# A change to a kernel

A Trainium2 kernel in Tile. Each change is traced through the code before it is run; then its result is given, and at the end why.

## The inputs

From the reference program:

~~~python
D_MODEL = 1024
BATCH = 1
SEQ = 512
DEPTH = 1
CHUNK = 64
Q_BLOCK = 128
DA_HEADS = 4
DA_HEAD_DIM = 64
DA_WIDTH = DA_HEADS * 2 * DA_HEAD_DIM
SB_HEADS = 8
SB_HEAD_DIM = 64
SB_WIDTH = SB_HEADS * SB_HEAD_DIM
MIX_WIDTH = DA_WIDTH + SB_WIDTH
IN_WIDTH = 3 * DA_WIDTH + 3 * SB_WIDTH
REL_BUCKETS = 32
REL_MAX_DIST = 128
N_GROUPS = 4
EXPERTS_PER_GROUP = 8
N_EXPERTS = N_GROUPS * EXPERTS_PER_GROUP
TOP_K = 2
EXPERT_HIDDEN = 512
MOE_BLOCK = 256
EPS = 1e-6
CTX_LEN = 256
GRID_W = 64
FOURIER_GROUPS = 4
FOURIER_GROUP_DIM = 128
FOURIER_WIDTH = FOURIER_GROUPS * FOURIER_GROUP_DIM
MLA_HEADS = 8
QK_NOPE_DIM = 64
QK_ROPE_DIM = 32
V_HEAD_DIM = 64
Q_LORA_RANK = 256
KV_LORA_RANK = 128
MIX_WIDTH_2 = FOURIER_WIDTH + MLA_HEADS * V_HEAD_DIM
KV_COL = FOURIER_WIDTH + Q_LORA_RANK
IN_WIDTH_2 = FOURIER_WIDTH + Q_LORA_RANK + KV_LORA_RANK + QK_ROPE_DIM
D_FF = -(-8 * D_MODEL // (3 * 256)) * 256
ROPE_BASE = 10000.0
NORM_EPS = 1e-6
_drawn_inputs = setup_inputs
def setup_inputs(seed=0):
    out = dict(first_inputs(seed))
    for name, value in second_inputs(seed + 1).items():
        if name != "x":
            out[name + "_2"] = value
    return out
def setup_inputs(seed=0):
    import zlib
    import numpy as np
    out = dict(_drawn_inputs(seed))
    spreads = {}
    factors = {'qn_g': 2.677,
     'kn_g': 3.153,
     'lam_q1': 62.068,
     'sb_out_g': 2.824,
     'b_router_g': 53.608,
     'b_router_e': 6.544,
     'ctx_2': 3.155,
     'g_q_a_2': 8.0,
     'g_kv_a_2': 2.978,
     'lam_k2': 2.77,
     'subln_g': 4.071,
     'g_ffn': 2.86,
     'b_ada_2': 3.83,
     'g_post_mix_2': 4.877,
     'g_pre_ffn_2': 3.261,
     'g_post_ffn_2': 4.54}
    for name, (base, spread) in spreads.items():
        noise = np.random.default_rng([zlib.crc32(name.encode()), seed]).standard_normal(out[name].shape)
        drawn = base * np.exp(spread * noise) if base else spread * noise
        out[name] = __import__('jax').numpy.asarray(drawn.astype(out[name].dtype))
    for name, factor in factors.items():
        out[name] = (out[name] * factor).astype(out[name].dtype)
    return out
~~~

## The kernel

This version passes the check below. Parts that the changes do not touch are left out, as marked.

~~~python
import collections
import contextlib
import itertools
import math
import numpy as np
import concourse.bass as bass
from concourse import mybir
F32 = mybir.dt.float32
F32R = mybir.dt.float32r
BF16 = mybir.dt.bfloat16
I32 = mybir.dt.int32
AF = mybir.ActivationFunctionType
# ... lines 13 to 16 left out
P = 128
S = 512
D = 1024
NT = S // P
KD = D // P
EPS = 1e-6
NEG = -1e30
def constants():
# ... lines 25 to 31 left out
    tok = np.arange(S)
    f = np.float32(10000.0) ** (-np.arange(8, dtype=np.float32) / np.float32(8))
    ang = np.stack([(tok // 64)[:, None].astype(np.float32) * f, (tok % 64)[:, None].astype(np.float32) * f], 1)
    rope = np.stack([np.cos(ang), np.sin(ang)], 1)
    c["rope"] = np.ascontiguousarray(rope.reshape(NT, P, 32).transpose(1, 0, 2)).astype(np.float32)
    a = 2 * np.pi / S * (np.outer(np.arange(S), np.arange(256)) % S)
# ... lines 38 to 42 left out
    c["iota"] = np.arange(S, dtype=np.float32)[None, :]
# ... lines 44 to 57 left out
def packed(I):
    c = constants()
    f = lambda a: np.asarray(a).reshape(-1)
    rows = np.zeros((P, P), np.float32)
    r = 0
    for nm, k in ROWS:
        rows[r:r + k] = f(I[nm]).reshape(k, -1) if f(I[nm]).size == k * P else np.tile(f(I[nm]), 2)
        r += k
    sq = c.pop("sq")
    c["sq"] = np.concatenate([sq[:, :P], rows, sq[:, P:]], axis=1)
# ... lines 68 to 71 left out
    c["flat"] = np.concatenate([f(c.pop("iota")), f(I["b_router_g"]), f(I["b_router_e"])])[None]
# ... lines 73 to 75 left out
_INS = ['x', 'w_in', 'w_o', 'w1', 'w3', 'w2', 'ctx_2', 'w_ada_2', 'w_in_2', 'w_q_b_2', 'w_kv_b_2', 'w_fourier_2',
# ... lines 77 to 80 left out
class K:
    def __init__(self, tc, I, out, upto=9):
        self.tc, self.nc, self.I, self.out = tc, tc.nc, I, out
        self.n = 0
        self.upto = upto
        with (
            tc.tile_pool(name="const", bufs=1) as cp,
            tc.tile_pool(name="keep", bufs=1) as kp,
            tc.tile_pool(name="sm", bufs=4) as sm,
            tc.tile_pool(name="dram", bufs=1, space=DRAM) as dp,
        ):
            self.cp, self.kp, self.sm, self.dp = cp, kp, sm, dp
            pool = lambda nm, bufs=1: tc.tile_pool(name=nm, bufs=bufs, reuse_waits="tile")
            with tc.tile_pool(name="xgp", bufs=2) as self.xp, contextlib.ExitStack() as banks:
                banks.enter_context(self.banks())
                with (pool("wsp", 3) as self.sp, tc.tile_pool(name="wst", bufs=NW) as self.wp,
                      tc.tile_pool(name="p1", bufs=1) as p1):
# ... lines 98 to 111 left out
    def banks(self):
        tc = self.tc
        with (
            tc.tile_pool(name=self.name("acc"), bufs=4, space=PSUM, reuse_waits="tile") as self.pa,
            tc.tile_pool(name=self.name("ps"), bufs=3, space=PSUM, reuse_waits="tile") as self.pq,
            tc.tile_pool(name=self.name("po"), bufs=1, space=PSUM, reuse_waits="tile") as self.po,
        ):
            yield
    def name(self, s):
        self.n += 1
        return f"{s}_{self.n}"
    def psum(self):
        t = self.pq.tile([P, 512], F32, tag="ps", name=self.name("ps"))
        return t
# ... lines 126 to 133 stand in the diff
        return tuple(self.kp.tile([P, 4, S], F32R, tag=f"{b}{i}", name=self.name(f"{b}{i}")) for b in ("hi", "lo"))
    def both(self):
        return self.picker([self.half(0), self.half(1)])
    @staticmethod
    def picker(hs):
        return lambda k, s=slice(None): tuple(b[:, k % 4, s] for b in hs[k // 4])
    def xg(self, dt=F32):
        return self.xp.tile([P, 4, 512], dt, tag="xg", name=self.name("xg"))
    def slot(self, dt=F32):
        return self.wp2.tile([P, 2048], dt, tag="w", name=self.name("w"))
    def expert(self, ws, tiles=None):
        out = []
        for i in range(2):
            out.append([])
# ... lines 148 to 159 stand in the diff
        return self.wp.tile([P, 4096], F32, tag="w", name=self.name("w"))
    def chunk(self, src):
        w = self.big()
        k, n = src.shape[1], src.shape[2]
        v = w[:, :k * n].rearrange("p (k n) -> p k n", k=k)
        self.nc.sync.dma_start(v, src)
        return v
    def split(self, src, gain=None, dst=None, eng=None):
        nc = self.nc
        m, n = src.shape
        if dst is None:
            dst = [self.sp.tile([P, 512], F32R, tag=f"w{b}", name=self.name(f"w{b}"))[:m, :n] for b in ("hi", "lo")]
        if gain is not None:
            self.split_to(*dst, src, gain)
            return dst
        hi, lo = dst
        nc.scalar.activation(hi, src, AF.Copy)
        (eng or nc.vector).tensor_tensor(lo, src, hi.bitcast(F32), ALU.subtract)
        return hi, lo
    def mm3(self, out, a, b, first, last):
# ... lines 180 to 182 left out
        mm(out, a[1], b[0], start=False, stop=last)
    def rsqrt(self, ss, scale, n):
        m = self.sm.tile([P, 16], F32, tag="rs_m", name=self.name("rs_m"))[:, :n]
        y = self.sm.tile([P, 16], F32, tag="rs_y", name=self.name("rs_y"))[:, :n]
        t = self.sm.tile([P, 16], F32, tag="rs_t", name=self.name("rs_t"))[:, :n]
# ... lines 188 to 190 left out
    def rsqrt1(self, scale, s0, s1=None):
        v = self.nc.vector
        m = self.sm.tile([P, 1], F32, tag="r1_m", name=self.name("r1_m"))
        y = self.sm.tile([P, 1], F32, tag="r1_y", name=self.name("r1_y"))
        t = self.sm.tile([P, 1], F32, tag="r1_t", name=self.name("r1_t"))
# ... lines 196 to 199 left out
    def newton(self, m, y, t):
        v = self.nc.vector
        v.tensor_scalar(y.bitcast(I32), m.bitcast(I32), -0.5, 1597463007.0 - 2.0 ** 22 - 2.0 ** 30, ALU.mult, ALU.add)
        for _ in range(3):
# ... lines 204 to 211 left out
        nc, I, cp = self.nc, self.I, self.cp
# ... lines 213 to 229 left out
        ps = self.psum()
# ... lines 231 to 239 left out
        nc, I, cp = self.nc, self.I, self.cp
# ... lines 241 to 254 left out
    def norm_rows(self, src, sq):
        nc = self.nc
        nt = src.shape[1]
        ss = self.sm.tile([P, 16], F32, tag="ss", name=self.name("ss"))
        for t in range(nt):
            nc.scalar.activation(sq[:, :D], src[:, t, :], AF.Square, accum_out=ss[:, t:t + 1])
        return self.rsqrt(ss[:, :nt], 1.0 / D, nt)
    def split_to(self, hi, lo, src, gain):
        nc = self.nc
        nc.scalar.activation(hi, src, AF.Identity, scale=gain)
        nc.vector.scalar_tensor_tensor(lo, src, gain, hi.bitcast(F32), ALU.mult, ALU.subtract)
    def phase1(self, p1):
        nc, I, tc = self.nc, self.I, self.tc
        v, sc, te, gp = nc.vector, nc.scalar, nc.tensor, nc.gpsimd
        T = lambda shape, nm, dt=F32, bufs=1: p1.tile(shape, dt, tag=nm, bufs=bufs, name=self.name(nm))
# ... lines 270 to 273 left out
        parts = [[self.xg(F32R) for _ in range(2)], [T([P, 4, S], nm, F32R) for nm in ("daq", "dak")]]
        gain = lambda k: self.cv("g_attn", k)
        def columns(t):
            for i in range(2):
# ... lines 278 to 280 left out
                hi, lo = (b[:, :, t * P:(t + 1) * P] for b in halves[i])
                pv = ps.rearrange("p (j q) -> p j q", j=4)
                sc.activation(hi, pv, AF.Copy)
                v.tensor_tensor(lo, pv, hi.bitcast(F32), ALU.subtract)
        columns(0)
        ac = [self.accum() for _ in range(NT)]
        for t in range(NT):
            s = slice(t * P, (t + 1) * P)
            for k in range(KD):
                wb = [b[k // 4][:, k % 4, :] for b in parts]
                if t == 0:
                    self.split(w[:, k, :], gain(k), wb)
# ... lines 293 to 295 left out
        ss = self.sm.tile([P, 16], F32, tag="ss", name=self.name("ss"))
        for t in range(NT):
            for i in range(2):
                sc.activation(T([P, S], "nsq", bufs=2), self.xin[:, t, i * S:(i + 1) * S], AF.Square,
# ... lines 300 to 304 left out
        for i, f in enumerate((0.125, -0.125)):
            v.tensor_scalar(rq[:, i, :], rx, f, None, ALU.mult)
        dav = [T([P, S], f"dav{t}") for t in range(NT)]
# ... lines 308 to 314 left out
        ps, ps2 = self.psum(), self.psum()
# ... lines 316 to 322 left out
        bias = T([P, 4, S], "bias")
        a = sk[:, :512]
        for i in range(4):
            nc.sync.dma_start(bias[32 * i:32 * i + 32],
                              bass.AP(a.tensor, a.offset + 127 - 32 * i, [[639, 32], [640 * 32, 4], [1, S]]))
# ... lines 328 to 340 left out
        rrow = T([P, S], "wt", bufs=3)
        ps = self.psum()
        for t in range(NT):
            te.matmul(ps[:, t * P:(t + 1) * P], rx[:, t:t + 1].to_broadcast([P, P]), self.ident, start=True, stop=True)
        sc.activation(rrow, ps, AF.Copy)
        halves = [slice(64 * a, 64 * a + 64) for a in range(2)]
        sbq = self.kp.tile([P, 4, 2, S], F32R, tag="x", name="sbq")
        sbk = [[T([P, S], f"sb{'qk'[a]}{j}", F32R) for a in range(2)] for j in range(4)]
        klo = self.xg(F32R)
        sbv = self.xg()
        sbv = [sbv[:, t, :] for t in range(NT)]
        daq = T([P, 4, S], "daq")
        dak = T([P, 4, S], "dak")
        def proj_cols(c, dst, lo, twice):
            w = self.chunk(win[:, :, c * 512:(c + 1) * 512])
            ac = [self.accum() for _ in range(4)]
            for k in range(KD):
                wh, wl = self.split(w[:, k, :], gain(k))
                for j in range(4):
                    s = slice(j * P, (j + 1) * P)
                    self.mm3(ac[j], (wh[:, s], wl[:, s]), hx(k), k == 0, k == KD - 1)
                yield
            for j in range(4):
                t = ac[j]
                if twice:
                    t = T([P, S], "g", bufs=3)
                    v.tensor_tensor(t, ac[j], rrow, ALU.mult)
                his = [b[r] for b, r in zip(dst[j], halves)]
                for r, hi in zip(halves, his):
                    sc.activation(hi, t[r], AF.Copy)
                for r, hi in zip(halves, his):
                    v.tensor_tensor(lo[j][r], t[r], hi.bitcast(F32), ALU.subtract)
                for a in range(2):
                    o = halves[1 - a]
                    gp.dma_start(dst[j][a][o], (dst[j][a] if twice else lo[j])[halves[a]])
        def proj_rows(c, done):
            w = self.chunk(win[:, :, c * 512:(c + 1) * 512])
            ac = [self.accum() for _ in range(4)]
            for k in range(KD):
                wb = self.split(w[:, k, :], gain(k))
                for t in range(NT):
                    s = slice(t * P, (t + 1) * P)
# ... lines 383 to 385 left out
                yield
# ... lines 387 to 453 left out
        def attention(kinds, fill):
            turns = [(f, t, j) for f in kinds for t in range(4) for j in range(4)]
            todo = collections.defaultdict(list)
# ... lines 457 to 511 left out
        def da_front(t, h):
# ... lines 513 to 530 left out
            if h == 0:
                nr.append(self.sm.tile([P, 4], F32, tag="nr", name=self.name("nr")))
# ... lines 533 to 556 left out
        def out_split(n):
# ... lines 558 to 562 left out
            for k in range(4):
                src = self.wo_raw[:, k, n * 512:n * 512 + 512]
                hi, lo = (b[:, k, :] for b in self.wos[n])
# ... lines 566 to 575 left out
        def gate():
# ... lines 577 to 582 left out
        nc, I = self.nc, self.I
        v, sc, te, gp = nc.vector, nc.scalar, nc.tensor, nc.gpsimd
# ... lines 585 to 595 left out
    def ada_chunk(self, T, cs, wa, c):
        nc, I = self.nc, self.I
        v, sc, te, gp = nc.vector, nc.scalar, nc.tensor, nc.gpsimd
        ba = self.cols[:, self.col["b_ada_2"]:self.col["b_ada_2"] + 48]
        w = self.chunk(wa[:, :, c * 512:(c + 1) * 512])
        ps = self.accum()
# ... lines 602 to 605 left out
        ev = self.hid()
        sc.activation(ev, ps, AF.Copy)
        cs = slice(c * 512, c * 512 + 512)
        for i in range(2 if c < 4 else 1):
            nc.scalar.dma_start(self.adr[:, i, cs], ev[i:97 + i:32, :])
    def ada_end(self, T):
        nc, kp = self.nc, self.kp
        v, te, gp = nc.vector, nc.tensor, nc.gpsimd
        ra = self.hid().rearrange("p (j c) -> p j c", j=4)[:64]
        for i, n in enumerate((48, 16)):
            gp.dma_start(ra[48 * i:48 * i + n], self.adr[:, i, :n * P].rearrange("j (b p) -> b j p", p=P))
        ps = self.psum()
        for j in range(4):
            te.matmul(ps[:, :64], ra[:, j, :], self.ident[:64, :64], start=j == 0, stop=j == 3)
        ba = self.cols[:, self.col["b_ada_2"]:self.col["b_ada_2"] + 48]
        v.tensor_tensor(self.mod[:, :48], ps[:, :48], ba, ALU.add)
        v.tensor_tensor(self.mod[:, 48:], ps[:, 48:64], ba[:, :16], ALU.add)
        gm = T([P, 16], "gmc")
        for i, nm in enumerate(("g_post_mix_2", "g_post_ffn_2")):
            g = self.cols[:, self.col[nm]:self.col[nm] + KD]
            v.tensor_tensor(gm[:, 8 * i:8 * i + 8], self.mod[:, 16 + 24 * i:24 + 24 * i], g, ALU.mult)
        ps = self.psum()
        te.transpose(ps[:16, :P], gm, self.ident)
        gr = T([16, P], "gmr")
        v.tensor_copy(gr, ps[:16, :P])
        self.gm = self.dp.tile([2, D], F32, name="gm")
        gp.dma_start(self.gm.rearrange("i (k p) -> (i k) p", p=P), gr)
        self.gain = kp.tile([P, 3, KD], F32, name="gain")
        for i, (nm, m) in enumerate((("g_pre_mix_2", 8), ("g_pre_ffn_2", 32), ("g_pre_mix_2", 56))):
            g = self.cols[:, self.col[nm]:self.col[nm] + KD]
            v.scalar_tensor_tensor(self.gain[:, i, :], self.mod[:, m:m + 8], 1.0, g, ALU.add, ALU.mult)
        self.shift = [self.mod[:, i:i + 8] for i in (0, 24, 48)]
    def modulated(self, src, which, dst, tmp):
        nc = self.nc
        v, sc, te, gp = nc.vector, nc.scalar, nc.tensor, nc.gpsimd
        nt = src.shape[1]
        n = nt * P
        for k in range(KD):
            ps = self.accum()
            for t in range(nt):
                te.transpose(ps[:, t * P:(t + 1) * P], src[:, t, k * P:(k + 1) * P], self.ident)
            h = tmp()
            hi, lo = dst(k)
            v.tensor_scalar(h[:, :n], ps[:, :n], self.gain[:, which, k:k + 1], self.shift[which][:, k:k + 1],
                            ALU.mult, ALU.add)
            sc.activation(hi, h[:, :n], AF.Copy)
            gp.tensor_tensor(lo, h[:, :n], hi.bitcast(F32), ALU.subtract)
            yield
    def latent(self, ps, rows, ss, gains, dst):
# ... lines 655 to 657 left out
        nc.vector.tensor_scalar(rows, ps, rs, None, ALU.mult)
        for i, (g, d) in enumerate(zip(gains, dst)):
            tp = self.accum()
            nc.tensor.transpose(tp[:, :P], rows[:, i * P:(i + 1) * P], self.ident)
            self.split_to(*d, tp[:, :P], g)
    def sumsq(self, ps, junk, ss=None):
        if ss is None:
            ss = self.sm.tile([P, 1], F32, tag="ss1", name=self.name("ss1"))
        self.nc.scalar.activation(junk, ps, AF.Square, accum_out=ss)
        return ss
    def context(self, junk, xv, w, tmp):
        nc = self.nc
        v, sc, te, gp = nc.vector, nc.scalar, nc.tensor, nc.gpsimd
# ... lines 671 to 674 left out
        hl = [self.slot(F32R).rearrange("p (k s) -> p k s", k=KD) for _ in range(2)]
        dst = lambda k: [b[:, k, :] for b in hl]
        yield
        yield from self.modulated(xv, 2, dst, tmp)
        ac = [self.accum() for _ in range(NC)]
        for k in range(KD):
            wb = self.split(w[:, k, :])
            for t in range(NC):
                s = slice(t * P, (t + 1) * P)
                self.mm3(ac[t][:, :160], [d[:, s] for d in dst(k)], wb, k == 0, k == KD - 1)
        yield
        for t in range(NC):
            s = slice(t * P, (t + 1) * P)
# ... lines 688 to 691 left out
            yield
    def router_operands(self):
        nc, I = self.nc, self.I
        v, gp = nc.vector, nc.gpsimd
        T = lambda shape, nm, dt=F32: self.cp.tile(shape, dt, name=self.name(nm))
        tt, ts = v.tensor_tensor, v.tensor_scalar
        E, CAP = 32, 64
        flat = T([P, S + 36], "flat")
        nc.sync.dma_start(flat, I["flat"].to_broadcast([P, S + 36]))
        iota, br = flat[:, :S], flat[:, S:]
# ... lines 702 to 712 left out
        ts(desc, iota[:, :8], -1.0, 8.0, ALU.mult, ALU.add)
        iota1 = T([P, CAP], "iota1")
        ts(iota1, iota[:, :CAP], 1.0, None, ALU.add)
        self.router = iota, iota1, desc, g2, wr, br, rt, tok1, small
    def phase2(self, p2):
        nc, I, tc = self.nc, self.I, self.tc
        v, sc, te, gp = nc.vector, nc.scalar, nc.tensor, nc.gpsimd
        T = lambda shape, nm, dt=F32, bufs=1: p2.tile(shape, dt, tag=nm, bufs=bufs, name=self.name(nm))
        tt, ts, stt = v.tensor_tensor, v.tensor_scalar, v.scalar_tensor_tensor
        E, CAP = 32, 64
        iota, iota1, desc, g2, wr, br, rt, tok1, _ = self.router
        load = {}
        def weights(i):
            if i < E // 2 and i not in load:
                load[i] = [self.expert([I[nm][0, 2 * i + a].rearrange("(p k) n -> p k n", p=P) for a in range(2)])
                           for nm in ("w1", "w3", "w2")]
# ... lines 729 to 732 left out
        Ab = T([P, NT, E], "Ab", BF16)
        rk = T([P, NT, E], "rk")
        st = T([P, NT, 84], "st")
        rs = T([P, NT, 4, 2, 9], "rs", F32R)
        def project(t, n):
            cs = slice(n * 512, n * 512 + 512)
            ac = self.accum()
# ... lines 740 to 744 left out
            junk = T([P, S], "pm")
            sc.activation(junk, x, AF.Square, accum_out=st[:, t, n:n + 1])
        def logits(t):
            xk = self.x[:, t, :].rearrange("q (p k) -> q k p", k=KD)
            ps = self.psum()
            for i in range(2):
# ... lines 751 to 753 left out
                hT = self.hid()
                sc.activation(hT, pt, AF.Copy)
                for k in range(4):
                    te.matmul(ps[:, :36], hT[:, k * P:(k + 1) * P], wr[:, 4 * i + k, :],
                              start=i + k == 0, stop=i + k == 4)
            return ps
        def route(t, ps, rstd):
            f = st[:, t, 4:]
            pos = iter(range(80))
            def new(n):
                i = next(pos)
                for _ in range(n - 1):
                    next(pos)
# ... lines 767 to 792 left out
            for u in range(t + 1):
                te.matmul(ps[:, 64:64 + E], self.tri if u == t else self.ones, Ab[:, u, :], start=u == 0, stop=u == t)
            stt(rk[:, t, :], ps[:, 64:64 + E], 1.0, Ab[:, t, :], ALU.add, ALU.mult)
# ... lines 796 to 808 left out
        def spread(t, rstd):
            if hs[t // 2] is None:
                hs[t // 2] = self.half(1 - t // 2)
            hi, lo = hv(t, 0), hv(t, 1)
            xk = self.x[:, t, :].rearrange("q (p k) -> q k p", k=KD)
            r = lambda b: b.rearrange("q (k p) -> q k p", k=KD)
            sc.activation(r(hi), xk, AF.Copy, scale=rstd)
            if t == 2:
                for h in (slice(0, KD // 2), slice(KD // 2, KD)):
                    xs = T([P, S], "pm").rearrange("q (k p) -> q k p", p=P)
                    gp.tensor_scalar(xs, xk[:, h], rstd, None, ALU.mult)
                    gp.tensor_tensor(r(lo)[:, h], xs, r(hi)[:, h].bitcast(F32), ALU.subtract)
            else:
                stt(r(lo), xk, rstd, r(hi).bitcast(F32), ALU.mult, ALU.subtract)
        def onehot(G, u, t):
            tt(G[:, t, :].rearrange("p (e s) -> p e s", e=4), iota1[:, None, :].to_broadcast([P, 4, CAP]),
               rk[:, t, u * 4:(u + 1) * 4, None].to_broadcast([P, 4, CAP]), ALU.is_equal)
        def gather(xg, G, ks):
            for k in ks:
                ps = self.psum()
                for i, (b, t) in enumerate((b, t) for t in range(NT) for b in range(2)):
                    te.matmul(ps[:, :2 * P], hv(t, b)[:, k * P:(k + 1) * P], G[:, t, :],
                              start=i == 0, stop=i == 2 * NT - 1)
                scaled(xg[:, k, :], ps[:, :2 * P], k)
        def scaled(dst, ps, k):
            if k % 2:
                sc.activation(dst, ps, AF.Copy, scale=g2[:, k:k + 1])
            else:
                ts(dst, ps, g2[:, k:k + 1], None, ALU.mult)
        def slots(G, u):
            ps = self.psum()
# ... lines 840 to 847 stand in the diff
            pv = ps[:, :36].rearrange("p (j b c) -> p j b c", j=2, b=2)
            cols = T([P, 2, 9], "slot_col")
            v.tensor_copy(cols, pv[:, :, 0, :])
            tt(cols, cols, pv[:, :, 1, :], ALU.add)
            cf = cols.rearrange("p j c -> p (j c)")
            gc = T([P, 2, 2], "gc", bufs=2)
            e = 4 * (u % 2)
# ... lines 855 to 861 stand in the diff
        for i, (t, n) in enumerate(((0, 0), (0, 1), (1, 0), (1, 1), (2, 1), (3, 1), (2, 0), (3, 0))):
            project(t, n)
            if i in (1, 3, 6, 7):
                rstd[t] = self.rsqrt1(1.0 / D, st[:, t, 0:1], st[:, t, 1:2])
                ps = logits(t)
                route(t, ps, rstd[t])
                onehot(G, 0, t)
        for t in range(NT):
            spread(t, rstd[t])
        def table():
            ps = self.psum()
            for t in range(NT):
# ... lines 874 to 886 stand in the diff
            tt(past, past, blk[:, 0, None, :].to_broadcast([P, NB, E]), ALU.mult)
            v.tensor_reduce(tab[:, :, 1], past, AX.X, ALU.add)
            tt(tab[:, :, 1], iota1[:, :NB], tab[:, :, 1], ALU.subtract)
            ts(tab[:, :, 1], tab[:, :, 1], float(CAP), None, ALU.mult)
            tabi = T([1, NB + 1], "tabi", I32)
            v.tensor_copy(tabi[:, :NB], tab[:1, :, 0])
            v.tensor_copy(tabi[:, NB:], blk[:1, 2, E - 1:])
            return tab, tabi
        NB, NX = 15, S // CAP - 1
        new_xg = lambda: self.xg().rearrange("p a (b s) -> p (a b) s", b=2)
        xg = new_xg()
        acs = [self.accum() for _ in range(4)] + [self.psum() for _ in range(3)]
        acs.append(self.po.tile([P, 512], F32, tag="o", name=self.name("o")))
        part = lambda k: acs[k][:, :2 * P]
        for t in range(NT):
            for k in range(KD):
                for b in range(2):
                    te.matmul(part(k), hv(t, b)[:, k * P:(k + 1) * P], G[:, t, :],
# ... lines 905 to 931 stand in the diff
        _, (nb,) = nc.values_load_multi_w_load_instructions(tabi[:, NB:], min_val=0, max_val=NB)
        with tc.For_i(0, nb, 1) as ib:
            cur = T([P, 2], "cur")
            v.tensor_copy(cur, tab[:, bass.ds(ib, 1), :].rearrange("p o i -> p (o i)"))
# ... lines 936 to 942 stand in the diff
                tt(pk[:, t], rk[:, t, :].rearrange("p (g e) -> p g e", g=4), eq4, ALU.mult)
            v.tensor_reduce(rv[:, :, 0], pk.rearrange("p t g e -> p t (g e)"), AX.X, ALU.add)
            for t in range(NT):
                tt(pk[:, t], rt[:, t, :, :8], eq4, ALU.mult)
            v.tensor_reduce(rv[:, :, 1], pk.rearrange("p t g e -> p t (g e)"), AX.X, ALU.add)
            v.tensor_copy(rv[:, :, 2], tok1)
            ts(rv[:, :, 0], rv[:, :, 0], cur[:, 1:2], None, ALU.subtract)
            G = new_G()
            for t in range(NT):
                ts(G[:, t, :CAP], iota1, rv[:, t, 0:1], None, ALU.is_equal)
            ps = self.psum()
            for t in range(NT):
                te.matmul(ps[:CAP, :2], G[:, t, :CAP].bitcast(F32), rv[:, t, 1:], start=t == 0, stop=t == NT - 1)
            gc = T([P, 2, 2], "gc", bufs=2)
            v.tensor_copy(gc[:CAP, 0, :1], ps[:CAP, :1])
            ts(gc[:CAP, 1, :1], ps[:CAP, 1:2], -1.0, None, ALU.add)
            xg = new_xg()
            for k in range(KD):
                ps = self.psum()
                for i, (b, t) in enumerate((b, t) for t in range(NT) for b in range(2)):
                    te.matmul(ps[:, :CAP], hv(t, b)[:, k * P:(k + 1) * P], G[:, t, :CAP],
                              start=i == 0, stop=i == 2 * NT - 1)
# ... lines 965 to 971 stand in the diff
        w = [half(self.slot(), 416) for _ in range(2)]
        for i in range(2):
            self.nc.sync.dma_start(w[i], win[:, 4 * i:4 * i + 4, 512:928])
        ws = [[half(self.slot(F32R), 416) for _ in range(2)] for _ in range(2)]
        self.wl = lambda k: [b[k // 4][:, k % 4, :] for b in ws]
        self.free = [self.slot() for _ in range(6)]
        wu = [half(self.slot(), 512) for _ in range(2)]
        for i in range(2):
            self.nc.sync.dma_start(wu[i], win[:, 4 * i:4 * i + 4, :512])
        self.wu = lambda k: wu[k // 4][:, k % 4, :]
        def split_next():
            for k in range(KD):
# ... lines 984 to 1027 stand in the diff
        with contextlib.ExitStack() as again:
            with pool("mix") as self.pm:
                self.mix = [None, None]
                heads = pool("heads")
                self.ph = heads.__enter__()
                with pool("p3f") as p:
                    self.fourier(p, u)
                banks.close()
                with pool("p3b") as p:
                    self.attend2(p)
                heads.__exit__(None, None, None)
                again.enter_context(self.banks())
                with pool("p3c") as p:
                    y = p.tile([P, NT, D], F32, name="y_mix")
                    ready = self.mix_out(p, y)
                    halves = [self.half(0), self.half(1)]
                    tmp = lambda: p.tile([P, S], F32, tag="h", bufs=2, name=self.name("h"))
# ... lines 1045 to 1048 left out
    def pair(self, tag):
        t = self.pm.tile([P, 4096], F32R, tag=tag, name=self.name(tag))
        t = t.rearrange("p (b k s) -> p b k s", b=2, k=4)
        return t[:, 0], t[:, 1]
    def project2(self, p):
        nc, I = self.nc, self.I
        v, sc, te, gp = nc.vector, nc.scalar, nc.tensor, nc.gpsimd
        T = lambda shape, nm, dt=F32, bufs=1: p.tile(shape, dt, tag=nm, bufs=bufs, name=self.name(nm))
        tmp = lambda: T([P, S], "h", bufs=2)
        win = I["w_in_2"][0].rearrange("(k p) n -> p k n", p=P)
        rows, xn0, xn1, xc, wc, junk = self.free
        xn = [xn0, xn1]
        rows = rows[:, :NT * 416].rearrange("p (t n) -> p t n", t=NT)
# ... lines 1062 to 1069 left out
        lat = [self.xg(F32R).rearrange("p a s -> p (a s)") for _ in range(2)]
        self.qa = [b[:, :2 * S].rearrange("p (k s) -> p k s", k=2) for b in lat]
        self.kv = [b[:, 2 * S:2 * S + 768] for b in lat]
# ... lines 1073 to 1076 left out
        ac = [self.accum() for _ in range(NT)]
        later = []
        def finish(t):
            row = rows[:, t, :]
            sc.activation(row, ac[t][:, :416], AF.Copy)
            ss = self.sm.tile([P, 2], F32, tag="ssn", name=self.name("ssn"))
            cols = slice(0, 256), slice(256, 384)
            for i, c in enumerate(cols):
                sc.activation(T([P, 256], "sq")[:, :c.stop - c.start], row[:, c], AF.Square,
                              scale=(1.0 / 16, 2 ** -3.5)[i], accum_out=ss[:, i:i + 1])
            rs = self.rsqrt(ss, 1.0, 2)
            for i, c in enumerate(cols):
                v.tensor_scalar(row[:, c], row[:, c], rs[:, i:i + 1], None, ALU.mult)
            self.rotate(self.kr[:, 2 + t, None, :], row[:, None, 384:], t, T)
            def turn():
                s = slice(t * P, (t + 1) * P)
                ps = self.accum()
                for i in range(3):
                    te.transpose(ps[:, i * P:(i + 1) * P], row[:, i * P:(i + 1) * P], self.ident)
# ... lines 1096 to 1098 left out
            later.append(turn)
        for t in (0, 0, 1, 2, 3):
            next(nt[t])
        for t in range(NT):
            for k in range(KD):
                wb = self.wl(k)
                if k == 2 and t < NT - 1:
                    next(nt[t + 1])
                self.mm3(ac[t][:, :416], hx(k, slice(t * P, (t + 1) * P)), wb, k == 0, k == KD - 1)
            finish(t)
        ac = self.others()
        for k in range(KD):
            wh, wl = self.split(self.wu(k))
            for j in range(4):
                s = slice(j * P, (j + 1) * P)
# ... lines 1114 to 1116 left out
            for _ in range(3):
                next(context, None)
        for _ in context:
            pass
        u = self.half(1)
        for j in range(4):
            sc.activation(u[0][:, j, :], ac[j], AF.Copy)
            v.tensor_tensor(u[1][:, j, :], ac[j], u[0][:, j, :].bitcast(F32), ALU.subtract)
        return u
    def fourier(self, p, u):
        nc, I = self.nc, self.I
        v, sc, te, gp = nc.vector, nc.scalar, nc.tensor, nc.gpsimd
        T = lambda shape, nm, dt=F32, bufs=1: p.tile(shape, dt, tag=nm, bufs=bufs, name=self.name(nm))
        tmp = self.pm.tile([P, 4096], F32, tag="mix0", name=self.name("dft"))
# ... lines 1131 to 1140 left out
        heads = self.heads(0, kt, self.accum, tmp[:, 3328:], tmp[:, 2816:3328])
        for _ in range(4):
            next(heads)
        ab = [T([P, 4, 2, P], f"ab{b}", F32R) for b in range(2)]
        for i in range(2):
# ... lines 1146 to 1148 left out
            sc.activation(ab[0][:, :, i, :], pv, AF.Copy)
# ... lines 1150 to 1153 left out
        for t in range(NT):
            sc.activation(dh[0][:, t], dt[:, t], AF.Copy)
# ... lines 1156 to 1158 left out
        def first(g):
            ua = [b[:, g % 2] for b in um]
            for t in range(NT):
                ps = self.psum()
                s = slice(t * P, (t + 1) * P)
# ... lines 1164 to 1166 left out
                sc.activation(ua[0][:, t], pv, AF.Copy)
# ... lines 1168 to 1171 left out
        for g in range(4):
            cs = [self.accum() for _ in range(2)]
# ... lines 1174 to 1183 left out
            sc.activation(c1, cs[0][:, :258], AF.Copy)
            f = T([P, S], "f", bufs=1)
# ... lines 1186 to 1188 left out
            hi, lo = (b[:, g, :] for b in self.mix[0])
            sc.activation(hi, f, AF.Copy)
            gp.tensor_tensor(lo, f, hi.bitcast(F32), ALU.subtract)
            for _ in range(3):
                next(heads, None)
        for _ in heads:
            pass
    def heads(self, g, kt, bank, wqv, wkv):
        nc, I = self.nc, self.I
        v, sc, te, gp = nc.vector, nc.scalar, nc.tensor, nc.gpsimd
        T = lambda shape, nm, dt=F32, bufs=1: self.ph.tile(shape, dt, tag=nm, bufs=bufs, name=self.name(nm))
# ... lines 1200 to 1207 left out
        def columns(r, dst, s):
# ... lines 1209 to 1212 left out
            sc.activation(dst[0][:96, :, s], pv, AF.Copy)
            v.tensor_tensor(dst[1][:96, :, s], pv, dst[0][:96, :, s].bitcast(F32), ALU.subtract)
        wks = self.split(wkv)
        wqs = [self.split(wqv[:, k, :]) for k in range(2)]
        last = None
        for i in range(6 + NT):
            r = T([P, 4, 96], "rows", bufs=2)
            ps = bank()
            if i < 6:
                t, dst = i, kT
                s = slice(t * P, (t + 1) * P)
# ... lines 1224 to 1227 left out
            else:
                t, dst = i - 6, qT
                s = slice(t * P, (t + 1) * P)
# ... lines 1231 to 1234 left out
            sc.activation(r[:, :, :64], pv[:, :, :64], AF.Copy)
            if last:
                columns(*last)
            last = r, dst, s
            yield
        columns(*last)
    def rotate(self, dst, src, t, T):
        v = self.nc.vector
        nh = src.shape[1]
# ... lines 1244 to 1247 left out
        for i in range(2):
            v.tensor_tensor(m[2 * i], h(src, i), cos, ALU.mult)
            v.tensor_tensor(m[2 * i + 1], h(src, 1 - i), sin, ALU.mult)
        v.tensor_tensor(h(dst, 0), m[0], m[1], ALU.subtract)
        v.tensor_tensor(h(dst, 1), m[2], m[3], ALU.add)
    def attend2(self, p):
        nc, tc = self.nc, self.tc
        v, sc, te, gp = nc.vector, nc.scalar, nc.tensor, nc.gpsimd
        T = lambda shape, nm, dt=F32, bufs=1: p.tile(shape, dt, tag=nm, bufs=bufs, name=self.name(nm))
        scale = 96.0 ** -0.5
        self.mix[1] = self.pair("mix1")
        with (
            tc.tile_pool(name="ps_s", bufs=2, space=PSUM, reuse_waits="tile") as pss,
            tc.tile_pool(name="ps_t", bufs=3, space=PSUM, reuse_waits="tile") as pst,
            tc.tile_pool(name="ps_o", bufs=1, space=PSUM, reuse_waits="tile") as pso,
        ):
# ... lines 1264 to 1296 left out
            def end(g, t, o, sums):
# ... lines 1298 to 1300 left out
                def turn():
# ... lines 1302 to 1305 left out
                    hi, lo = (b[:, 2 * g:2 * g + 2, t * P:(t + 1) * P] for b in self.mix[1])
# ... lines 1307 to 1313 left out
            for g in range(2):
# ... lines 1315 to 1320 left out
                todo = collections.defaultdict(list)
# ... lines 1322 to 1346 left out
        self.nc.scalar.activation(junk, ac, AF.Square, accum_out=ss)
# ... lines 1348 to 1354 left out
    def normed_tile(self, which, t, y, dst, tmp):
        nc = self.nc
        v, sc, te, gp = nc.vector, nc.scalar, nc.tensor, nc.gpsimd
        ss = self.sm.tile([P, 2], F32, tag="ssn", name=self.name("ssn"))[:, :1]
        x = self.x[:, t, :]
        sc.activation(y, x, AF.Square, accum_out=ss)
# ... lines 1361 to 1363 left out
        for i in range(2):
# ... lines 1365 to 1376 left out
            hi, lo = (b[:, :, t * P:(t + 1) * P] for b in dst[i])
# ... lines 1378 to 1384 left out
        for _ in range(2):
# ... lines 1386 to 1392 left out
        nc, I = self.nc, self.I
        wo = I["w_out_2"][0].rearrange("(k p) n -> p k n", p=P)
        ho = self.picker(self.mix)
        T = lambda shape, nm, dt=F32, bufs=1: p.tile(shape, dt, tag=nm, bufs=bufs, name=self.name(nm))
# ... lines 1397 to 1400 left out
        ac = [self.accum() for _ in range(NT)]
# ... lines 1402 to 1422 left out
        ac = [self.accum() for _ in range(4)]
# ... lines 1424 to 1433 left out
    def ffn(self, p, hx, first):
        nc, I = self.nc, self.I
        v, sc, te, gp = nc.vector, nc.scalar, nc.tensor, nc.gpsimd
        T = lambda shape, nm, dt=F32, bufs=1: p.tile(shape, dt, tag=nm, bufs=bufs, name=self.name(nm))
# ... lines 1438 to 1465 left out
        for n in range(2):
            cs = slice(n * 512, n * 512 + 512)
            ac = [self.accum() for _ in range(NT)]
            for c in range(3):
                nj = 8 if c < 2 else 6
                w = self.chunk(wd[:, c * 8:c * 8 + nj, cs])
                last = n == 1 and c == 2
# ... lines 1473 to 1511 left out
~~~

## The check

Each version is built for the chip and then run in the instruction-level simulator with its race detector on. The run must end, and the outputs must be finite and agree with the reference within bounds. A version can fail by a data race, a semaphore race, a deadlock, NaN or inf, wrong values, a read of memory that it has not written, or a refusal by the build. The simulator fills memory that was never written with NaN and refuses most reads of bytes that still belong to an earlier tile. Tile gives a tile its slot at its first write; tiles of one tag take their slots in the order in which the code first writes them, while other ready work may be reordered; a deadlock over slots is found when the kernel is built.

## Change 1, to the kernel above

~~~diff
--- before.py
+++ after.py
@@ -126,8 +126,8 @@
     def accum(self):
         t = self.pa.tile([P, 512], F32, tag="acc", name=self.name("acc"))
         return t
-    def hid(self):
-        return self.sm.tile([P, S], F32, tag="hid", bufs=2, name=self.name("hid"))
+    def hid(self, dt=F32):
+        return self.sm.tile([P, S], dt, tag="hid", bufs=2, name=self.name("hid"))
     def others(self):
         return [self.psum() for _ in range(3)] + [self.po.tile([P, 512], F32, tag="o", name=self.name("o"))]
     def half(self, i):
@@ -148,12 +148,8 @@
             for src in ws:
                 k, n = src.shape[1], src.shape[2]
                 w = tiles.pop(0) if tiles else self.slot()
-                if k == KD:
-                    w = w.rearrange("p (k n) -> p k n", n=n)
-                    self.nc.sync.dma_start(w, src[:, i * k // 2:(i + 1) * k // 2, :])
-                else:
-                    w = w.rearrange("p (k n) -> p k n", k=k)
-                    self.nc.sync.dma_start(w, src[:, :, i * n // 2:(i + 1) * n // 2])
+                w = w.rearrange("p (k n) -> p k n", n=n)
+                self.nc.sync.dma_start(w, src[:, i * k // 2:(i + 1) * k // 2, :])
                 out[i].append(w)
         return out
     def big(self):
@@ -840,8 +836,9 @@
             for t in range(NT):
                 te.matmul(ps[:18, :2 * P], rs[:, t, u // 2].rearrange("p b c -> p (b c)"), G[:, t, :],
                           start=t == 0, stop=t == NT - 1)
-            row = T([P, S], "pm")[:18, :2 * P]
+            row = T([18, 2 * P], "row")
             sc.activation(row, ps[:18, :2 * P], AF.Copy)
+            yield
             ps = self.psum()
             for j in range(2):
                 te.transpose(ps[:, 18 * j:18 * j + 18], row[:, j * P:(j + 1) * P], self.ident[:18, :18])
@@ -855,7 +852,7 @@
             v.tensor_copy(gc[:64, 0, :], cf[:64, e:e + 12:11])
             v.tensor_copy(gc[64:, 0, :], cf[64:, e + 1:e + 13:11])
             ts(gc[:, 1, :], cf[:, 8:18:9], -1.0, None, ALU.add)
-            return gc
+            yield gc
         rstd = [None] * NT
         new_G = lambda: T([P, NT, 4 * CAP], "G", F32R)
         G = new_G()
@@ -874,13 +871,13 @@
                 te.matmul(ps[:, :E], self.ones, Ab[:, t, :], start=t == 0, stop=t == NT - 1)
             lim = T([P, NX], "lim")
             ts(lim, iota1[:, :NX], float(CAP), None, ALU.mult)
-            more = T([P, E, NX], "more")
+            more = T([P, 480], "past")[:, :E * NX].rearrange("p (e x) -> p e x", e=E)
             tt(more, ps[:, :E, None].to_broadcast([P, E, NX]), lim[:, None, :].to_broadcast([P, E, NX]), ALU.is_gt)
             blk = T([P, 3, E], "blk")
             v.tensor_reduce(blk[:, 0, :], more, AX.X, ALU.add)
             v.memset(blk[:, 1, :], 1.0)
             v.tensor_tensor_scan(blk[:, 2, :], blk[:, 1, :], blk[:, 0, :], 0.0, ALU.mult, ALU.add)
-            past = T([P, NB, E], "past")
+            past = T([P, 480], "past").rearrange("p (b e) -> p b e", b=NB)
             tt(past, blk[:, 2, None, :].to_broadcast([P, NB, E]), iota[:, :NB, None].to_broadcast([P, NB, E]), ALU.is_le)
             tab = T([P, NB, 2], "tab")
             v.tensor_reduce(tab[:, :, 0], past, AX.X, ALU.add)
@@ -905,27 +902,43 @@
                               start=t + b == 0, stop=t + b == NT)
         for k in range(KD):
             scaled(xg[:, k, :], part(k), k)
-        gc = slots(G, 0)
+        _, gc = slots(G, 0)
+        combine = []
         for i in range(E // 2):
             u = i // 2 + 1
+            todo = [[] for _ in range(5)]
+            j = i % 2
             if 0 < i < E // 2 - 2:
                 if i % 2 == 0 or i == 1:
                     nx = new_xg()
                     G = new_G()
                     for t in range(NT):
                         onehot(G, u, t)
-                    ngc = slots(G, u)
-                gather(nx, G, range(4 * (i % 2) if i > 1 else 0, 4 * (i % 2) + 4))
-            j = i % 2
+                    sl = slots(G, u)
+                    todo[1].append(lambda s=sl: next(s))
+                    got = []
+                    todo[3].append(lambda s=sl, g=got: g.append(next(s)))
+                    if i == 1:
+                        todo[0].append(lambda x=nx, g=G: gather(x, g, range(4)))
+                k0 = 4 * j
+                todo[2].append(lambda x=nx, g=G, k=k0: gather(x, g, (k, k + 1)))
+                todo[3].append(lambda x=nx, g=G, k=k0: gather(x, g, (k + 2, k + 3)))
+            for p, f in zip((0, 1), combine):
+                todo[p].append(f)
             weights(i)
             w1, w3, w2 = load.pop(i)
             last = i == E // 2 - 1
             if last:
                 more = self.next_weights()
-            self.expert_pair(T, xg, j * P, w1, w3, w2, gc[:, 0, j:j + 1], gc[:, 1, j:j + 1], iota,
-                             self.split_next if last else None)
+                todo[4].append(self.split_next)
+            combine = self.expert_pair(T, xg, j * P, w1, w3, w2, gc[:, 0, j:j + 1], gc[:, 1, j:j + 1], iota, todo)
+            if last:
+                for f in combine:
+                    f()
             if j:
-                xg, gc = nx, ngc
+                xg = nx
+                if i < E // 2 - 1:
+                    gc, = got
             if i == 0:
                 tab, tabi = table()
                 self.ada_end(T)
@@ -936,7 +949,7 @@
             ei = nc.sync.value_load(tabi[:, bass.ds(ib, 1)], min_val=0, max_val=E - 1)
             eq = T([P, E], "xeq")
             ts(eq, iota[:, :E], cur[:, 0:1], None, ALU.is_equal)
-            pk = T([P, NT, 4, 8], "xpk")
+            pk = T([P, 480], "past")[:, :128].rearrange("p (t g e) -> p t g e", t=NT, g=4)
             eq4 = eq.rearrange("p (g e) -> p g e", g=4)
             rv = T([P, NT, 3], "xrv")
             for t in range(NT):
@@ -965,7 +978,8 @@
                 ts(xg[:, k, :CAP], ps[:, :CAP], g2[:, k:k + 1], None, ALU.mult)
             w1, w3, w2 = (self.expert([I[nm][0, bass.ds(ei, 1)].rearrange("o (p k) n -> p (o k) n", p=P)],
                                       more[2 * i:2 * i + 2]) for i, nm in enumerate(("w1", "w3", "w2")))
-            self.expert_pair(T, xg, 0, w1, w3, w2, gc[:, 0, :1], gc[:, 1, :1], iota)
+            for f in self.expert_pair(T, xg, 0, w1, w3, w2, gc[:, 0, :1], gc[:, 1, :1], iota):
+                f()
     def next_weights(self):
         half = lambda b, n: b[:, :4 * n].rearrange("p (k n) -> p k n", k=4)
         win = self.I["w_in_2"][0].rearrange("(k p) n -> p k n", p=P)
@@ -984,44 +998,58 @@
                 self.split(w[k // 4][:, k % 4, :], None, self.wl(k), self.nc.gpsimd)
         self.split_next = split_next
         return self.free
-    def expert_pair(self, T, xg, c0, w1, w3, w2, gate, tok, iota, between=None):
+    def expert_pair(self, T, xg, c0, w1, w3, w2, gate, tok, iota, todo=()):
         nc = self.nc
         v, sc, te, gp = nc.vector, nc.scalar, nc.tensor, nc.gpsimd
         ne = len(w1[0])
         m = 64 * ne
+        rows = [slice(64 * e, 64 * e + 64) for e in range(ne)]
+        def between(i):
+            for f in todo[i] if todo else ():
+                f()
         ac = [self.accum() for _ in range(2)]
-        for w, a in zip((w1, w3), ac):
-            for k in range(KD):
-                for e in range(ne):
-                    r = slice(64 * e, 64 * e + 64)
-                    te.matmul(a[r, :], xg[:, k, c0 + 64 * e:c0 + 64 * e + 64], w[k // 4][e][:, k % 4, :],
-                              start=k == 0, stop=k == KD - 1)
-        h = self.hid()
-        sc.activation(h[:m], ac[0][:m], AF.Silu)
+        for q in range(4):
+            w, a = (w1, w3)[q // 2][q % 2], ac[q // 2]
+            for k in range(4):
+                for e, r in enumerate(rows):
+                    c = c0 + 64 * e
+                    te.matmul(a[r, :], xg[:, 4 * (q % 2) + k, c:c + 64], w[e][:, k, :],
+                              start=q % 2 + k == 0, stop=q % 2 + k == 4)
+            if q == 1:
+                h = self.hid()
+                sc.activation(h[:m], ac[0][:m], AF.Silu)
+            elif q < 3:
+                between(q // 2)
         v.scalar_tensor_tensor(h[:m], ac[1][:m], gate[:m], h[:m], ALU.mult, ALU.mult)
+        between(2)
         ps = self.psum()
         for k in range(4):
             te.transpose(ps[:, k * m:(k + 1) * m], h[:m, k::4], self.ident[:m, :m])
         hT = self.hid().rearrange("p (k s) -> p k s", k=4)
-        v.tensor_copy(hT[:, :, :m], ps[:, :4 * m].rearrange("p (k s) -> p k s", k=4))
+        sc.activation(hT[:, :, :m], ps[:, :4 * m].rearrange("p (k s) -> p k s", k=4), AF.Copy)
+        between(3)
         pm = T([P, S], "pm", F32R)
         v.tensor_scalar(pm[:m], iota[:m], tok[:m], None, ALU.is_equal)
+        y = [self.accum() for _ in range(2)]
+        for k in range(4):
+            for n in range(2):
+                for e, r in enumerate(rows):
+                    te.matmul(y[n][r, :], hT[:, k, r], w2[k // 2][e][:, k % 2, n * 512:n * 512 + 512],
+                              start=k == 0, stop=k == 3)
+        between(4)
+        ys = []
         for n in range(2):
+            ys.append(self.split(y[n][:m], None, [T([P, S], f"y{b}", F32R)[:m] if n else self.hid(F32R)[:m]
+                                                  for b in ("hi", "lo")]))
+        def back(n):
             cs = slice(n * 512, n * 512 + 512)
-            y = self.accum()
-            for k in range(4):
-                for e in range(ne):
-                    r = slice(64 * e, 64 * e + 64)
-                    te.matmul(y[r, :], hT[:, k, r], w2[n][e][:, k, :], start=k == 0, stop=k == 3)
-            if n and between:
-                between()
-            yh, yl = self.split(y[:m])
             for t in range(NT):
                 ps = self.psum()
                 l = pm[:m, t * P:(t + 1) * P]
-                te.matmul(ps, l, yh, start=True, stop=False)
-                te.matmul(ps, l, yl, start=False, stop=True)
+                for i in range(2):
+                    te.matmul(ps, l, ys[n][i], start=i == 0, stop=i == 1)
                 v.tensor_tensor(self.x[:, t, cs], ps, self.x[:, t, cs], ALU.add)
+        return [lambda n=n: back(n) for n in range(2)]
     def phase3(self, u, banks):
         tc = self.tc
         pool = lambda nm: tc.tile_pool(name=nm, bufs=1, reuse_waits="tile")
~~~

### Trace

1. The diff, in order.
- `hid(dt)`: tag "hid", pool sm, `bufs=2`, now also F32R.
- `expert`: w2 is split by k, not by columns.
- `slots`: becomes a generator; `row` gets its own tag "row", [18, 256]; `gc` is yielded.
- `table`: `more` and `past` share tag "past", [P, 480].
- Expert loop: gathers, slots and the former second half of each pair move into `todo[0..4]`; `combine` carries two closures into the next trip.
- Dynamic loop: `pk` takes tag "past"; the returned closures are run at once.
- `expert_pair`: matmuls in four quarters, `hT` copied on ScalarE, two y banks, the n=0 split in two `hid(F32R)` tiles, the n=1 split in "yhi"/"ylo", and `back(n)` returned.

2. Weight shapes. w1/w3 have k=8, n=512: a half holds 4×512 = 2048 elements, equal to the slot. w2 has k=4, n=1024: a half holds 2×1024 = 2048. The reader uses `w2[k // 2][e][:, k % 2, n * 512:...]`, so k=3 reads half 1, index 1. w1 reads `w[e][:, k, :]` with `w1[q % 2]`, against xg index `4 * (q % 2) + k`. These match.

3. Start flags. For q=0, k=0: `q % 2 + k == 0`, start. For q=1, k=3: sum 4, stop. But q=0, k=4 does not occur and q=1, k=0 gives 1, so there is one start and one stop per group and row half. The two e halves occupy partitions 0-63 and 64-127, which are different quadrants, so by the Trainium skill's PSUM page one start does not clear the other's bits. y[0] and y[1] are separate banks.

4. The `slots` generator. `_, gc = slots(G, 0)` takes None and then gc, and the generator ends. At i=1, `todo[1]` advances to the bare yield and `todo[3]` appends gc to `got`. At the end of i=1, `gc, = got` has exactly one element. At i=2 a new `got` is filled, and it is consumed at the end of i=3. At i=12 and 13 it happens with u=7; at i=14 and 15 nothing is built, and i=15 skips `gc, = got`. `nx` still exists at i=15. The bindings are sound.

5. Tag "past". NX = 512/64 − 1 = 7, so `more` uses 32·7 = 224 of 480 elements; `past` uses 15·32 = 480; `pk` uses 4·4·8 = 128. `more` is last read by the reduce into `blk[:, 0]`, before the next tile of the tag is written. `past` is last read before the loop. No overlap of lifetimes arises.

6. Tags "pm", "yhi", "ylo" with one buffer each. In trip i+1, `between(1)` runs back(1) at q=2, and the new pm is written after `between(3)`. The new yhi/ylo are written later still. Their last readers come first in code.

7. Tag "acc", four banks: ac[0], ac[1], y[0], y[1]. y is consumed by the splits within the same call, so the next call's ac tiles can get banks.

8. Tag "hid", two slots, through i=0. The writes in order are h0 (Silu), hT0 (Copy), then at the end `self.hid(F32R)` twice for n=0: yh0 and yl0. h0 is last read by the transposes and hT0 by the y matmuls. So yh0 and yl0 can take the two slots. Their last readers are `te.matmul(ps, l, ys[n][i], ...)` inside back(0), which is not emitted here: it is returned as `combine[0]`.

9. Is back(0) emitted before the next hid tile in an ordinary trip? In trip i+1, `zip((0, 1), combine)` puts it in `todo[0]`, run after q=0. `h = self.hid()` comes at q=1. So h finds its slot freed. The last trip, i=15, runs `for f in combine: f()` directly, and the dynamic loop does too. These close.

10. Is there another user of "hid" between the end of trip 0 and q=0 of trip 1? Yes: after `expert_pair` for i=0, `if i == 0:` runs `table()` and `self.ada_end(T)`. `ada_end` opens with `ra = self.hid()...[:64]` and `gp.dma_start(ra[48 * i:48 * i + n], ...)`. That is the fifth hid tile from trip 0 on, while yh0 and yl0 hold both slots. Partial partition use does not help, since a slot is per tag.

11. Could back(0) run ahead of `ada_end` and free a slot? Release of yh0 and yl0 needs all accessors, the last being back(0)'s matmuls at t=3. Those write `ps = self.psum()`, tag "ps", three banks. In code order `ada_end` has already taken `ps = self.psum()`, first written by `te.matmul(ps[:, :64], ra[:, j, :], self.ident[:64, :64], ...)`, which reads ra. Tiles of one tag are first written in code order, so no back(0) psum tile may be written before that `ada_end` tile.

12. The cycle: ra's DMA waits for a hid slot; the slot waits for back(0)'s matmuls; their "ps" tiles come after `ada_end`'s "ps" tile; that tile's first write waits for ra. Before the change the yh/yl tiles came from `self.split`'s default tags and were consumed inside the same call, so hid was free at `ada_end`. Nothing breaks the circle: hid has `bufs=2`, and its slots are both occupied whatever order the engines choose.

13. Could hT0 or h0 leave a slot for ra? ra follows yh0 and yl0 in tag order; two tiles must fit in before it, and they fill both. No.

14. Remaining places. G has one buffer: at i=2, `new_G()` follows the i=1 gathers, which end in `todo[3]` of i=1. xg has two buffers: at i=2 the old xg of pair 0 is last read in trip 1's quarters. `hT` on ScalarE reads PSUM and writes SBUF, which is legal; `split` from PSUM on VectorE has only one PSUM input. These hold.

15. Weighing: values and shapes come out right everywhere checked. The hid cycle in trip 0 does not depend on timing and is met when slots are assigned, before any simulation. The forecast is a deadlock over the "hid" slots at `ada_end`.

Verdict before the run: it deadlocks (chance of passing: 4 in 100).

### Result

The version deadlocked.

~~~text
DeadlockException: Deadlock detected!
Tile G_778_3785 (needed by I-3786, InstTensorTensor from kernel.py::820) is waiting for a slot of tag 'G' of pool 'p2' (bufs=1); all of that tag's slots are held by G_731_3554.
Tile pm_770_3756 (needed by I-3757, InstTensorScalarPtr from kernel.py::1032) is waiting for a slot of tag 'pm' of pool 'p2' (bufs=1); all of that tag's slots are held by pm_711_3478.
Tile hid_725_3530 (needed by I-3531, InstDMACopy from kernel.py::612) is waiting for a slot of tag 'hid' of pool 'sm' (bufs=2); all of that tag's slots are held by hid_714_3498, hid_715_3499.
Tile w_789_3810 (needed by I-3811, InstDMACopy from kernel.py::152) is waiting for a slot of tag 'w' of pool 'wst2' (bufs=14); all of that tag's slots are held by w_740_3575, w_741_3577, w_742_3579, w_743_3581, w_779_3790, w_780_3792, w_781_3794, w_782_3796, w_783_3798, w_784_3800, w_785_3802, w_786_3804, w_787_3806, w_788_3808.
If the tiles on a line above must be live at the same time, raise bufs= for their tag or give some of them another tag.
  line 1536, in kernel: with _tile.TileContext(nc) as tc:
~~~

## Trying a fix

Steps 10 to 12 found this fault: `hid_725_3530` is the `ra` tile of `ada_end`, and `hid_714_3498` and `hid_715_3499` are trip 0's n=0 split. The repair must emit `back(0)` before `ada_end`; the G, pm and w lines are work queued behind the same circle.

~~~diff
--- before.py
+++ after.py
@@ -933,7 +933,8 @@
                 todo[4].append(self.split_next)
             combine = self.expert_pair(T, xg, j * P, w1, w3, w2, gc[:, 0, j:j + 1], gc[:, 1, j:j + 1], iota, todo)
-            if last:
+            if i == 0 or last:
                 for f in combine:
                     f()
+                combine = []
             if j:
                 xg = nx
~~~

Trip 0 now emits both closures before `table()` and `ada_end`, so the last readers of both hid tiles and their "ps" tiles precede `ra`. Clearing `combine` keeps trip 1 from adding the same products twice; every later trip still defers them. No tile or tag is added. What remains is a fault that the deadlock hid, such as a slot order in left-out lines; the printed orders of G, pm, xg, acc and gc all close, so passing is likely. Chance of passing: 85 in 100.

The patched version passed the check.

The run confirms that emitting trip 0's closures before `ada_end` cures the fault; the patched version was not run on a chip. It gives up trip 0's overlap, and `back(1)`, which reads "yhi" and "ylo", is moved without need. Emptying `combine` was not tested alone. "every later trip still defers them" is false: i=15 runs its closures at once. "The repair must emit `back(0)` before `ada_end`" says too much: a separate tag for `ra`, space permitting, would also break the circle, though it was not run.

## Why change 1 failed

A reader that the code emits late still holds its tile's slot, and its own output tile keeps its place in the code's write order. The circle closes through the order of first writes within a tag, here "ps"; that link is read from the code and is not printed in the message. Before the change each pair's split was read in the same call, under other tags, so neither condition arose at `ada_end`.

On a chip. The build stops while the instructions are being ordered, so no program exists and nothing reaches a chip.

The trace in hindsight. The verdict before the run was right, and by the real cause. Steps 10 to 12 decided it, and they hold. Recounted: `ra` is the fifth hid tile from trip 0 on (h, hT, hi, lo, `ra`); `more` uses 224 and `past` 480 of 480 elements; `todo[0]` and `todo[1]` run after q=0 and q=2. The result settles which two tiles hold the slots. The patched version keeps the weight split, the `slots` generator and the shared "past" tag, so the findings of steps 2, 4 and 5 agree with its pass. The "ps" link of step 11 rests on the write-order rule; the pass agrees with it but does not test it apart from the rest.

To carry over. When a tile's last readers are moved into a closure that runs in the next loop trip, list every request for its tag between the allocation and that closure, one-time calls at the end of a trip included. Then check whether the postponed readers depend on work that waits for the new request, through data or through the order of first writes within any tag.
